# A change to a kernel

A Trainium2 kernel in Tile for eight cores. Each change is traced through the code before it is run; then its result is given, and at the end why.

## The inputs

From the reference program:

~~~python
D_MODEL = 1024
BATCH = 1
SEQ = 1024
DEPTH = 1
CONV_WIDTH = D_MODEL // 2
CONV_KERNEL = 31
N_HEADS = 8
HEAD_DIM = 64
ATT_WIDTH = N_HEADS * HEAD_DIM
N_BRANCH = 2
D_FF = -(-8 * D_MODEL // (3 * 256)) * 256
IN_COLS = 2 * CONV_WIDTH + 3 * ATT_WIDTH + N_BRANCH * D_MODEL
Q_BLOCK = 128
EPS = 1e-6
kernel_name = "hybrid_conformer_stickbreaking_block"
_drawn_inputs = setup_float32
def setup_float32(seed: int = 0) -> dict:
    key = jax.random.key(0)
    ks = jax.random.split(key, 20)
    D = D_MODEL
    return {
        "x": _normal(ks[0], (BATCH, SEQ, D), 1.0),
        "c": _normal(ks[1], (BATCH, D), 1.0),
        "ada_w": _normal(ks[2], (DEPTH, D, 6 * D), D ** -0.5),
        "ada_b": _normal(ks[3], (DEPTH, 6 * D), 0.02),
        "pre_mix_g": 1.0 + _normal(ks[4], (DEPTH, D), 0.02),
        "post_mix_g": 1.0 + _normal(ks[5], (DEPTH, D), 0.02),
        "pre_ffn_g": 1.0 + _normal(ks[6], (DEPTH, D), 0.02),
        "post_ffn_g": 1.0 + _normal(ks[7], (DEPTH, D), 0.02),
        "w_in": _normal(ks[8], (DEPTH, D, IN_COLS), D ** -0.5),
        "conv_w": _normal(ks[9], (DEPTH, CONV_KERNEL, CONV_WIDTH), CONV_KERNEL ** -0.5),
        "conv_b": _normal(ks[10], (DEPTH, CONV_WIDTH), 0.02),
        "conv_ln_g": 1.0 + _normal(ks[11], (DEPTH, CONV_WIDTH), 0.02),
        "conv_ln_b": _normal(ks[12], (DEPTH, CONV_WIDTH), 0.02),
        "w_conv_out": _normal(ks[13], (DEPTH, CONV_WIDTH, D), CONV_WIDTH ** -0.5),
        "w_att_out": _normal(ks[14], (DEPTH, ATT_WIDTH, D), ATT_WIDTH ** -0.5),
        "w_o": _normal(ks[15], (DEPTH, D, D), D ** -0.5),
        "w_ffn_in": _normal(ks[16], (DEPTH, D, 2 * D_FF), D ** -0.5),
        "w_ffn_out": _normal(ks[17], (DEPTH, D_FF, D), D_FF ** -0.5),
    }
def setup_float32(seed=0):
    import zlib
    import numpy as np
    out = dict(_drawn_inputs(seed))
    spreads = {}
    factors = {'pre_mix_g': 4.644,
     'post_mix_g': 4.761,
     'pre_ffn_g': 4.712,
     'post_ffn_g': 23.298,
     'conv_b': 6.61,
     'conv_ln_g': 25.892,
     'conv_ln_b': 26.178}
    for name, (base, spread) in spreads.items():
        noise = np.random.default_rng([zlib.crc32(name.encode()), seed]).standard_normal(out[name].shape)
        drawn = base * np.exp(spread * noise) if base else spread * noise
        out[name] = __import__('jax').numpy.asarray(drawn.astype(out[name].dtype))
    for name, factor in factors.items():
        out[name] = (out[name] * factor).astype(out[name].dtype)
    return out
def setup_inputs():
    return {k: jnp.asarray(v).astype(jnp.bfloat16) for k, v in setup_float32(0).items()}
~~~

## The kernel

This version passes the check below. Lines that stand in the diff are not repeated here, as marked.

~~~python
from contextlib import ExitStack
from concourse import bass, mybir
from concourse.alu_op_type import AluOpType as ALU
from concourse.masks import make_identity
AF = mybir.ActivationFunctionType
BF = mybir.dt.bfloat16
F32 = mybir.dt.float32
I32 = mybir.dt.int32
# ... lines 9 to 16 stand in the diff
    pe, dve, act, pool_e, sp = nc.tensor, nc.vector, nc.scalar, nc.gpsimd, nc.sync
    SYNC = mybir.DependencyInfo(mybir.DependencyClass.Sync, mybir.DependencyReason.DATA)
    sb = es.enter_context(tc.sbuf_pool(name="sb", bufs=1))
    ps = es.enter_context(tc.psum_pool(name="ps", bufs=1))
    def T(name, shape, dt=BF, pool=None, **kw):
# ... lines 22 to 37 stand in the diff
    def bc(dst, src, **kw):
        i = nsem[0]
        nsem[0] += 1
        inc = cc.remote_dma_broadcast_einops(dst, src, remote_sem=cc.sems[i], **kw)
# ... lines 42 to 278 stand in the diff
        p = P([128, 512], tag="sm", bufs=1)
        for d in range(2):
# ... lines 281 to 350 stand in the diff
            a = T(f"aS{m}", [128, 512], pool=lp, tag=f"aS{m}", bufs=1)
# ... lines 352 to 378 stand in the diff
~~~

## The check

Each version is built for the chip and then run in the instruction-level simulator with its race detector on. The run must end, and the outputs must be finite and agree with the reference within bounds. A version can fail by a data race, a semaphore race, a deadlock, NaN or inf, wrong values, a read of memory that it has not written, or a refusal by the build. The simulator fills memory that was never written with NaN and refuses most reads of bytes that still belong to an earlier tile. Tile gives a tile its slot at its first write; tiles of one tag take their slots in the order in which the code first writes them, while other ready work may be reordered; a deadlock over slots is found when the kernel is built.

## Change 1, to the kernel above

~~~diff
--- before.py
+++ after.py
@@ -9,8 +9,9 @@
 GR = [list(range(8))]
 EPS = 1e-6
 NEG = -239616.0
+ALLC = ("core_a", "core_b", "hbm")
 def input_shard_spec():
-    return {}
+    return {"ada_w": (None, ALLC, None), "c": (None, ALLC)}
 def kernel(tc, ins, outs):
     nc = tc.nc
     es = ExitStack()
@@ -22,16 +23,15 @@
         return (pool or sb).tile(shape, dt, name=name, **kw)
     def P(shape, dt=F32, tag="mm", bufs=4, name=None):
         return ps.tile(shape, dt, name=name or tag, tag=tag, bufs=bufs)
-    mod1 = T("mod1", [128, 8, 2], F32)
-    mod2 = T("mod2", [128, 8, 4], F32)
+    mod1 = T("mod1", [128, 8, 16], F32)
+    mod2 = T("mod2", [128, 8, 32], F32)
     hA = [T(f"hA{h}", [128, 8, 8, 64]) for h in range(2)]
     h2A = [T(f"h2A{h}", [128, 8, 8, 64]) for h in range(2)]
     gR = [[T(f"gR{h}{i}", [128, 8, 64]) for i in range(2)] for h in range(2)]
     cR = [T(f"cR{h}", [128, 4, 64]) for h in range(2)]
     oR = [T(f"oR{h}", [128, 4, 64]) for h in range(2)]
     aR = [T(f"aR{h}", [128, 22, 64]) for h in range(2)]
-    FD = [nc.dram_tensor(f"FD{h}", [8, 128, 512], BF) for h in range(2)]
-    dsts = [mod1[:], mod2[:]] + [t[:] for t in hA + h2A + cR + oR + aR] + [t[:] for g in gR for t in g] + [t[:, :, :] for t in FD]
+    dsts = [mod1[:], mod2[:]] + [t[:] for t in hA + h2A + cR + oR + aR] + [t[:] for g in gR for t in g]
     NS = 24
     cc = es.enter_context(tc.collective(replica_groups=GR, shared_outs=dsts, sems=NS))
     nsem = [0]
@@ -42,237 +42,366 @@
         cc.wait_inc(cc.sems[i], inc, acquire=[dst])
     early = tc.sbuf_pool(name="early", bufs=1)
     ep = early.__enter__()
+    es.enter_context(tc.manual_schedule())
+    warm = T("warm", [128, 512])
+    dve.memset(warm[:], 0.0)
+    act.activation(warm[:, 0:1], warm[:, 0:1], AF.Sigmoid)
+    c1 = T("c1", [1, 128])
+    sp.dma_start(out=c1[:], in_=ins["c"][:, :])
+    ada1 = T("ada1", [128, 2048], pool=ep)
+    sp.dma_start(out=ada1[:], in_=ins["ada_w"][0][:, 0:2048])
     pid = sp.partition_id()
-    c8 = T("c8", [8, 128])
-    sp.dma_start(out=c8[:], in_=ins["c"][0].rearrange("(k p) -> k p", p=128))
-    ada1 = T("ada1", [128, 8, 256], pool=ep)
-    sp.dma_start(out=ada1[:], in_=ins["ada_w"][0].rearrange("(k p) c -> p k c", p=128)[:, :, bass.ds(pid * 256, 256)])
-    xh = [T(f"xh{h}", [128, 512]) for h in range(2)]
-    for h in range(2):
-        for d in range(2):
-            sp.dma_start(out=xh[h][64 * d:64 * d + 64, :], in_=ins["x"][0][bass.ds(pid * 64 + h * 512, 64), d * 512:(d + 1) * 512])
+    xh = T("xh", [128, 2, 512])
+    for d in range(2):
+        sp.dma_start(out=xh[64 * d:64 * d + 64], in_=ins["x"][0].rearrange("(h t) c -> t h c", h=2)[bass.ds(pid * 64, 64), :, d * 512:(d + 1) * 512])
     prm = T("prm", [128, 128])
     dve.memset(prm[:], 0.0)
-    sp.dma_start(out=prm[0:48, :], in_=ins["ada_b"][0].rearrange("(k p) -> k p", p=128))
+    act.dma_start(out=prm[0:48, :], in_=ins["ada_b"][0].rearrange("(k p) -> k p", p=128))
     for i, n in enumerate(["pre_mix_g", "post_mix_g", "pre_ffn_g", "post_ffn_g"]):
-        sp.dma_start(out=prm[48 + 8 * i:56 + 8 * i, :], in_=ins[n][0].rearrange("(k p) -> k p", p=128))
+        act.dma_start(out=prm[48 + 8 * i:56 + 8 * i, :], in_=ins[n][0].rearrange("(k p) -> k p", p=128))
     W = ins["w_in"][0].rearrange("(k p) c -> p k c", p=128)
     wi = T("wi", [128, 8, 576], pool=ep)
-    for i, base in ((0, 1024), (1, 1536), (2, 2048), (3, 0), (4, 512)):
-        sp.dma_start(out=wi[:, :, 64 * i:64 * i + 64], in_=W[:, :, bass.ds(pid * 64 + base, 64)])
-    for i, base in enumerate((2560, 3584)):
-        sp.dma_start(out=wi[:, :, 320 + 128 * i:448 + 128 * i], in_=W[:, :, bass.ds(pid * 128 + base, 128)])
-    for i, n in enumerate(["conv_ln_g", "conv_ln_b"]):
-        for f in range(4):
-            sp.dma_start(out=prm[80 + 4 * i + f:81 + 4 * i + f, :].rearrange("o (r p) -> o r p", r=8),
-                         in_=ins[n].rearrange("o (r f p) -> o f r p", f=4, p=16)[:, f])
-    for i in range(2):
-        sp.dma_start(out=prm[88:89, 64 * i:64 * i + 64], in_=ins["conv_b"][0:1, bass.ds(pid * 64, 64)])
-    cw = T("cw", [16, 2, 64])
-    dve.memset(cw[:], 0.0)
-    sp.dma_start(out=cw[0:15], in_=ins["conv_w"][0].rearrange("t c -> t c")[0:30].rearrange("(i two) c -> i two c", two=2)[:, :, bass.ds(pid * 64, 64)])
-    sp.dma_start(out=cw[15:16, 0, :], in_=ins["conv_w"][0][30:31, bass.ds(pid * 64, 64)])
-    ada2 = T("ada2", [128, 8, 512], pool=ep)
+    WSEG = ((1024, 64, 0), (1536, 64, 64), (2048, 64, 128), (0, 64, 192), (512, 64, 256), (2560, 128, 320), (3584, 128, 448))
+    def load_w(i):
+        base, n, o = WSEG[i]
+        return sp.dma_start(out=wi[:, :, o:o + n], in_=W[:, :, bass.ds(pid * n + base, n)])
+    def gate(dma, key):
+        tc.add_manual_dep(dma.ins, marks[key].ins.name, SYNC, reason="pace")
+    marks = {}
     ident = T("ident", [128, 128])
     make_identity(nc, ident[:])
-    identf = T("identf", [64, 64], F32)
-    dve.tensor_copy(identf[:], ident[0:64, 0:64])
+    mask = T("mask", [128, 128])
+    pool_e.memset(mask[:], NEG)
+    pool_e.affine_select(out=mask[:], in_=mask[:], compare_op=ALU.is_ge, fill=0.0, base=0, pattern=[[1, 128]], channel_multiplier=-1)
     id2 = T("id2", [128, 64])
     dve.tensor_tensor(id2[:], ident[:, 0:64], ident[:, 64:128], ALU.add)
     pairM = T("pairM", [128, 2, 64], F32)
     dve.tensor_copy(pairM[:], id2[:].unsqueeze(1).to_broadcast([128, 2, 64]))
-    zer = T("zer", [128, 1024])
-    dve.memset(zer[:], 0.0)
-    mask = T("mask", [128, 128])
-    dve.memset(mask[:], NEG)
-    pool_e.affine_select(out=mask[:], in_=mask[:], compare_op=ALU.is_ge, fill=0.0, base=0, pattern=[[1, 128]], channel_multiplier=-1)
     ones = T("ones", [128, 128])
     dve.memset(ones[:], 1.0)
     onesd = T("onesd", [128, 128])
     dve.memset(onesd[:], 1.0 / 512)
-    def rsqrt_col(ss, p, n):
-        v = T("rv", [128, 1], F32, tag="rv", bufs=4)
-        w = T("rw", [128, 1], F32, tag="rw", bufs=4)
-        y = T("ry", [128, 1], F32, tag="ry", bufs=4)
-        t = T("rt", [128, 1], F32, tag="rt", bufs=4)
-        dve.tensor_scalar(v[:p], ss, 1.0 / n, EPS, ALU.mult, ALU.add)
-        dve.tensor_scalar(w[:p], v[:p], -0.5, 0.0, ALU.mult, ALU.add)
-        dve.tensor_scalar(y[:p].bitcast(I32), v[:p].bitcast(I32), -0.5, 1597463007.0, ALU.mult, ALU.add)
+    identf = T("identf", [64, 64], F32)
+    pool_e.tensor_copy(identf[:], ident[0:64, 0:64])
+    zer = T("zer", [128, 1024])
+    pool_e.memset(zer[:], 0.0)
+    U2 = T("U2", [128, 1056])
+    pool_e.memset(U2[:], 0.0)
+    Rb = [T(f"Rb{i}", [128, 1032]) for i in range(2)]
+    for r in Rb:
+        pool_e.memset(r[:], 1.0)
+    def rsqrt_cols(ss, p, n, m=1):
+        w = T("rw", [128, 2], F32, tag="rw", bufs=4)
+        y = T("ry", [128, 2], F32, tag="ry", bufs=4)
+        t = T("rt", [128, 2], F32, tag="rt", bufs=4)
+        w, y, t = w[:p, 0:m], y[:p, 0:m], t[:p, 0:m]
+        dve.tensor_scalar(w, ss, -0.5 / n, -0.5 * EPS, ALU.mult, ALU.add)
+        dve.tensor_scalar(y.bitcast(I32), w.bitcast(I32), -0.5, 519526879.0, ALU.mult, ALU.add)
         for _ in range(2):
-            dve.scalar_tensor_tensor(t[:p], y[:p], w[:p], y[:p], ALU.mult, ALU.mult)
-            dve.scalar_tensor_tensor(y[:p], t[:p], 1.5, y[:p], ALU.add, ALU.mult)
+            if m == 1:
+                dve.scalar_tensor_tensor(t, y, w, y, ALU.mult, ALU.mult)
+            else:
+                dve.tensor_tensor(t, y, y, ALU.mult)
+                dve.tensor_tensor(t, t, w, ALU.mult)
+            dve.scalar_tensor_tensor(y, t, 1.5, y, ALU.add, ALU.mult)
         return y
-    junk = [T(f"junk{i}", [128, 512]) for i in range(2)]
-    jn = [0]
-    def row_rstd(src, n=1024):
-        ss = T("ss", [128, 1], F32, tag="ss", bufs=4)
-        jn[0] ^= 1
-        act.activation(junk[jn[0]][:], src, AF.Square, accum_out=ss[:])
+    junk = T("junk", [128, 512])
+    def sq_sum(src, ss):
+        act.activation(junk[:], src, AF.Square, accum_out=ss)
+    def pair_rstd(ss, m=1):
         sm = P([128, 8], tag="sm", bufs=1)
-        pe.matmul(sm[:, 0:1], lhsT=pairM[:].rearrange("p a b -> p (a b)"), rhs=ss[:], start=True, stop=True)
-        return rsqrt_col(sm[:, 0:1], 128, n)
-    def to_T(xs, A, B, dst):
+        pe.matmul(sm[:, 0:m], lhsT=pairM[:].rearrange("p a b -> p (a b)"), rhs=ss, start=True, stop=True)
+        return rsqrt_cols(sm[:, 0:m], 128, 1024, m)
+    def to_T(xs):
         tr = P([128, 4, 2, 64], BF, tag="tr", bufs=1)
         for kk in range(4):
             pe.transpose(tr[:, kk].rearrange("p d t -> p (d t)"), xs[:, kk * 128:(kk + 1) * 128], ident[:])
-        tmp = T("tTmp", [128, 2, 4, 64], F32, tag="tTmp", bufs=1)
-        dve.tensor_tensor(tmp[:], tr[:].rearrange("p k d t -> p d k t"),
+        return tr
+    def affine_T(tr, A, B, dst):
+        tmp = T("tTmp", [128, 2, 4, 64], tag="tTmp", bufs=1)
+        dve.tensor_tensor(tmp[:], tr.rearrange("p k d t -> p d k t"),
                           A.rearrange("p (d k) -> p d k", d=2).unsqueeze(3).to_broadcast([128, 2, 4, 64]), ALU.mult)
-        dve.tensor_tensor(dst.rearrange("p (d k) t -> p d k t", d=2), tmp[:],
-                          B.rearrange("p (d k) -> p d k", d=2).unsqueeze(3).to_broadcast([128, 2, 4, 64]), ALU.add)
-    cps = P([128, 8], BF, tag="sm", bufs=1)
-    pe.transpose(cps[:], c8[:], ident[0:8, 0:8])
-    csg = T("csg", [128, 8], F32)
-    act.activation(csg[:], cps[:], AF.Sigmoid)
-    cT = T("cT", [128, 8])
-    dve.tensor_tensor(cT[:], cps[:], csg[:], ALU.mult)
+        return dve.tensor_tensor(dst.rearrange("p (d k) t -> p d k t", d=2), tmp[:],
+                                 B.rearrange("p (d k) -> p d k", d=2).unsqueeze(3).to_broadcast([128, 2, 4, 64]), ALU.add)
+    cps = P([128, 2], BF, tag="sm", bufs=1)
+    pe.transpose(cps[:, 0:1], c1[:], ident[0:1, 0:1])
+    csg = T("csg", [128, 1], F32)
+    act.activation(csg[:], cps[:, 0:1], AF.Sigmoid)
+    cT = T("cT", [128, 1])
+    dve.tensor_tensor(cT[:], cps[:, 0:1], csg[:], ALU.mult)
     def modvec(ada, nch, dst, nm):
-        mp = P([128, 8], tag="sm", bufs=1)
+        mp = P([128, 32], tag="sm", bufs=1)
         for j in range(nch):
-            for k in range(8):
-                pe.matmul(mp[:, j:j + 1], lhsT=ada[:, k, j * 128:(j + 1) * 128], rhs=cT[:, k:k + 1], start=k == 0, stop=k == 7)
+            pe.matmul(mp[:, j:j + 1], lhsT=ada[:, j * 128:(j + 1) * 128], rhs=cT[:], start=True, stop=True)
         m = T(nm, [128, nch], F32)
-        dve.tensor_copy(m[:], mp[:, 0:nch])
+        marks[nm] = dve.tensor_copy(m[:], mp[:, 0:nch])
         bc(dst[:], m[:], repeat="R p f -> S p R f")
-    modvec(ada1, 2, mod1, "mo1")
-    xs1 = []
+    def modsum(src, o, n):
+        dve.tensor_reduce(md[:, o:o + n], src[:].rearrange("p r m -> p m r"), mybir.AxisListType.X, ALU.add)
+        dve.tensor_tensor(md[:, o:o + n], md[:, o:o + n], pT[:, o:o + n], ALU.add)
+    modvec(ada1, 16, mod1, "mo1")
+    load_w(0)
+    load_w(1)
+    pps = P([128, 128], BF, tag="ys", bufs=1)
+    pe.transpose(pps[:], prm[:], ident[:])
+    pT = T("pT", [128, 96], F32)
+    dve.tensor_copy(pT[:], pps[:, 0:96])
+    ssx = T("ssx", [128, 2], F32)
     for h in range(2):
-        rs = row_rstd(xh[h][:])
+        sq_sum(xh[:, h, :], ssx[:, h:h + 1])
+    rs = pair_rstd(ssx[:], 2)
+    trx = []
+    for h in range(2):
         xs = T(f"xs1{h}", [128, 512], pool=ep)
-        dve.tensor_scalar(xs[:], xh[h][:], rs[:], 0.0, ALU.mult, ALU.add)
-        xs1.append(xs)
-    pps = P([128, 128], BF, tag="sm", bufs=1)
-    pe.transpose(pps[:], prm[:], ident[:])
-    pT = T("pT", [128, 128], F32)
-    dve.tensor_copy(pT[:], pps[:])
+        dve.tensor_scalar(xs[:], xh[:, h, :], rs[:, h:h + 1], 0.0, ALU.mult, ALU.add)
+        tr = to_T(xs)
+        t = T(f"xT{h}", [128, 4, 2, 64], pool=ep)
+        act.activation(t[:], tr[:], AF.Copy)
+        trx.append(t)
+    for i in (2, 3, 4):
+        gate(load_w(i), "mo1")
     md = T("md", [128, 48], F32)
-    dve.tensor_tensor(md[:, 0:16], mod1[:].rearrange("p r j -> p (r j)"), pT[:, 0:16], ALU.add)
+    modsum(mod1, 0, 16)
     A1 = T("A1", [128, 8], F32)
     dve.scalar_tensor_tensor(A1[:], md[:, 8:16], 1.0, pT[:, 48:56], ALU.add, ALU.mult)
     for h in range(2):
         ht = T(f"hT{h}", [128, 8, 64])
-        to_T(xs1[h][:], A1[:], md[:, 0:8], ht[:])
+        marks["hT", h] = affine_T(trx[h][:], A1[:], md[:, 0:8], ht[:])
         bc(hA[h][:], ht[:], repeat="R p k t -> S p R k t")
-    cwp = P([128, 16], BF, tag="sm", bufs=1)
-    pe.transpose(cwp[:], cw[:].rearrange("i a c -> i (a c)"), ident[0:16, 0:16])
-    cwT = T("cwT", [128, 16])
+    for i in (5, 6):
+        gate(load_w(i), ("hT", 1))
+    pr2 = T("pr2", [16, 128])
+    dve.memset(pr2[:], 0.0)
+    for i, n in enumerate(["conv_ln_g", "conv_ln_b"]):
+        for f in range(4):
+            act.dma_start(out=pr2[4 * i + f:4 * i + f + 1, :].rearrange("o (r p) -> o r p", r=8),
+                          in_=ins[n].rearrange("o (r f p) -> o f r p", f=4, p=16)[:, f])
+    for i in range(2):
+        sp.dma_start(out=pr2[8:9, 64 * i:64 * i + 64], in_=ins["conv_b"][0:1, bass.ds(pid * 64, 64)])
+    cw = T("cw", [16, 2, 64])
+    dve.memset(cw[:], 0.0)
+    sp.dma_start(out=cw[0:15], in_=ins["conv_w"][0][0:30].rearrange("(i two) c -> i two c", two=2)[:, :, bass.ds(pid * 64, 64)])
+    sp.dma_start(out=cw[15:16, 0, :], in_=ins["conv_w"][0][30:31, bass.ds(pid * 64, 64)])
+    wps = P([128, 512], bufs=2)
+    for i in range(9):
+        w_ = pe.matmul(wps[:], lhsT=warm[:, 0:128], rhs=warm[:], start=True, stop=True)
+        if i == 0:
+            gate(w_, ("hT", 0))
+    cwp = P([128, 32], BF, tag="sm", bufs=1)
+    pe.transpose(cwp[:, 0:16], cw[:].rearrange("i a c -> i (a c)"), ident[0:16, 0:16])
+    pe.transpose(cwp[:, 16:32], pr2[:], ident[0:16, 0:16])
+    cwT = T("cwT", [128, 32])
     dve.tensor_copy(cwT[:], cwp[:])
+    cpar = T("cpar", [128, 16], F32)
+    dve.tensor_copy(cpar[:], cwp[:, 16:32])
     Dg = T("Dg", [128, 16, 64])
-    dve.tensor_tensor(Dg[:], id2[:].unsqueeze(1).to_broadcast([128, 16, 64]), cwT[:].unsqueeze(2).to_broadcast([128, 16, 64]), ALU.mult)
+    dve.tensor_tensor(Dg[:], id2[:].unsqueeze(1).to_broadcast([128, 16, 64]), cwT[:, 0:16].unsqueeze(2).to_broadcast([128, 16, 64]), ALU.mult)
+    AD = ins["ada_w"][0]
+    ada2 = T("ada2", [128, 4096], pool=ep)
+    wco = T("wco", [128, 4, 1024])
+    wao = T("wao", [128, 4, 1024])
+    wo = T("wo", [128, 8, 1024])
+    wf = T("wf", [128, 8, 704])
+    wfoA = T("wfoA", [128, 9, 1024])
+    wfo = [wfoA[:, F, :] for F in range(9)]
+    FI = ins["w_ffn_in"][0].rearrange("(k p) c -> p k c", p=128)
+    FO = ins["w_ffn_out"][0].rearrange("(r f p) c -> f r p c", f=22, p=16)
+    WO = ins["w_o"][0].rearrange("(k p) c -> p k c", p=128)
+    loads = []
+    def ld(dst, src):
+        loads.append(lambda: sp.dma_start(out=dst, in_=src))
+    for i in range(4):
+        ld(ada2[:, 1024 * i:1024 * i + 1024], AD[:, 2048 + 1024 * i:3072 + 1024 * i])
+    for t, n in ((wco, "w_conv_out"), (wao, "w_att_out")):
+        src = ins[n][0].rearrange("(r f p) c -> f r p c", f=4, p=16)
+        for f in range(4):
+            ld(t[:, f, :], src[f])
+    for k in range(8):
+        ld(wo[:, k, :], WO[:, k, :])
+    for k in range(4):
+        for i in range(2):
+            ld(wf[:, 2 * k:2 * k + 2, 352 * i:352 * i + 352], FI[:, 2 * k:2 * k + 2, bass.ds(pid * 352 + 2816 * i, 352)])
+    for F in range(9):
+        ld(wfo[F], FO[F])
+    def pace(inst, n=1):
+        for _ in range(n):
+            if loads:
+                d = loads.pop(0)()
+                tc.add_manual_dep(d.ins, inst.ins.name, SYNC, reason="pace")
     qT = T("qT", [64, 1024])
     kT = T("kT", [64, 1024])
     vt = T("vt", [128, 8, 64])
-    U2 = T("U2", [128, 1056])
-    dve.memset(U2[:], 0.0)
-    marks = {}
-    def mmK(out, h, c0, c1):
+    def mm8(out, w, c0, c1, src, n=1):
         for k in range(8):
-            i = pe.matmul(out, lhsT=wi[:, k, c0:c1], rhs=hA[h][:, :, k, :], start=k == 0, stop=k == 7)
+            i = pe.matmul(out, lhsT=w[:, k, c0:c1], rhs=src[:, :, k, :], start=k == 0, stop=k == 7)
+            if k % 4 == 3:
+                pace(i, n)
+            if k == 3:
+                yield
         return i
-    def proj_qk(h):
-        p = P([128, 512])
-        marks["qk", h] = mmK(p[:], h, 0, 128)
+    def proj_qk(h, n=1):
+        p = P([128, 512], bufs=2)
+        yield from mm8(p[:], wi, 0, 128, hA[h], n)
         act.activation(qT[:, h * 512:(h + 1) * 512], p[0:64, :], AF.Copy)
-        dve.tensor_copy(kT[:, h * 512:(h + 1) * 512], p[64:128, :])
-    def proj_v(h):
-        p = P([128, 4, 64])
+        act.activation(kT[:, h * 512:(h + 1) * 512], p[64:128, :], AF.Copy)
+        yield
+    def proj_v(h, n=1):
+        p = P([128, 4, 64], bufs=2)
         for b in range(4):
             for k in range(8):
                 for g in range(2):
                     i = pe.matmul(p[64 * g:64 * g + 64, b, :], lhsT=hA[h][:, 2 * b + g, k, :], rhs=wi[:, k, 128:192], start=k == 0, stop=k == 7)
-        marks["v", h] = i
+        pace(i, n)
         dve.tensor_copy(vt[:, 4 * h:4 * h + 4, :], p[:])
-    def proj_u(h):
-        p = P([128, 512])
-        marks["u", h] = mmK(p[:], h, 192, 320)
+    def proj_u(h, n=1):
+        p = P([128, 512], bufs=2)
+        yield from mm8(p[:], wi, 192, 320, hA[h], n)
         sg = T("usg", [64, 512], tag="usg", bufs=1)
         act.activation(sg[:], p[64:128, :], AF.Sigmoid)
         o = 30 + h * 512
         dve.tensor_tensor(U2[0:64, o:o + 512], p[0:64, :], sg[:], ALU.mult)
         dve.tensor_copy(U2[64:128, o - 1:o + 511], U2[0:64, o:o + 512])
-    def proj_g(h, i):
-        p = P([128, 512])
-        marks["g%d" % i, h] = mmK(p[:], h, 320 + 128 * i, 448 + 128 * i)
+        yield
+    def proj_g(h, i, n=1):
+        p = P([128, 512], bufs=2)
+        yield from mm8(p[:], wi, 320 + 128 * i, 448 + 128 * i, hA[h], n)
         gs = T(f"gS{h}{i}", [128, 512], pool=ep)
         act.activation(gs[:], p[:], AF.Sigmoid)
         bc(gR[h][i][:], gs[:], rearrange="R p (S t) -> S p R t", sizes=dict(t=64))
+        yield
     def conv(h):
-        p = P([128, 256], tag="ys", bufs=1)
+        p = P([128, 256], bufs=2)
         for i in range(16):
             for g in range(2):
                 c0 = h * 512 + g * 256 + 2 * i
-                pe.matmul(p[64 * g:64 * g + 64, :], lhsT=Dg[:, i, :], rhs=U2[:, c0:c0 + 256], start=i == 0, stop=i == 15)
+                m = pe.matmul(p[64 * g:64 * g + 64, :], lhsT=Dg[:, i, :], rhs=U2[:, c0:c0 + 256], start=i == 0, stop=i == 15)
+        pace(m, 2)
         cs = T("cS", [64, 512], tag="cS", bufs=2)
         for g in range(2):
-            dve.tensor_scalar(cs[:, g * 256:(g + 1) * 256], p[64 * g:64 * g + 64, :], pT[64 * g:64 * g + 64, 88:89], 0.0, ALU.add, ALU.add)
+            act.activation(cs[:, g * 256:(g + 1) * 256], p[64 * g:64 * g + 64, :], AF.Identity, bias=cpar[64 * g:64 * g + 64, 8:9])
         bc(cR[h][:], cs[:], rearrange="R (f p) (S t) -> S (R p) f t", sizes=dict(p=16, t=64))
-    Rb = [T(f"Rb{i}", [128, 1032]) for i in range(2)]
-    for r in Rb:
-        dve.memset(r[:], 1.0)
-    def attention(h):
-        o = P([64, 512], tag="o2", bufs=1)
-        for b in range(4 * h, 4 * h + 4):
-            L = (b + 1) * 128
-            nb = T("nb", [128, 1024], F32, tag="nb", bufs=2)
-            be = T("be", [128, 1024], tag="be", bufs=2)
-            for s0 in range(0, L, 512):
-                w = min(512, L - s0)
-                z = P([128, 512])
-                last = s0 + w == L
-                pe.matmul(z[:, 0:w], lhsT=qT[:, b * 128:(b + 1) * 128], rhs=kT[:, s0:s0 + w], start=True, stop=not last)
-                if last:
-                    pe.matmul(z[:, w - 128:w], lhsT=ident[:], rhs=mask[:], start=False, stop=True)
-                act.activation(nb[:, s0:s0 + w], z[:, 0:w], AF.Sigmoid, scale=-0.125)
-                act.activation(be[:, s0:s0 + w], z[:, 0:w], AF.Sigmoid, scale=0.125)
-            r = Rb[b % 2]
-            dve.tensor_tensor_scan(r[:, 2:L + 1][:, ::-1], nb[:, 1:L][:, ::-1], zer[:, 1:L], 1.0, ALU.mult, ALU.add)
-            dve.tensor_tensor(be[:, 0:L], be[:, 0:L], r[:, 2:L + 2], ALU.mult)
-            tr = P([128, 1024], BF, tag="tr", bufs=1)
-            for j in range(b + 1):
-                pe.transpose(tr[:, j * 128:(j + 1) * 128], be[:, j * 128:(j + 1) * 128], ident[:])
-            aT = T("aT", [128, 1024], tag="aT", bufs=2)
-            act.activation(aT[:, 0:L], tr[:, 0:L], AF.Copy)
-            for j in range(b + 1):
-                pe.matmul(o[:, (b % 4) * 128:(b % 4 + 1) * 128], lhsT=vt[:, j, :], rhs=aT[:, j * 128:(j + 1) * 128], start=j == 0, stop=j == b)
-        os_ = T("oS", [64, 512], tag="oS", bufs=2)
-        dve.tensor_copy(os_[:], o[:])
-        bc(oR[h][:], os_[:], rearrange="R (f p) (S t) -> S (R p) f t", sizes=dict(p=16, t=64))
-    def gate(dma, key):
-        tc.add_manual_dep(dma.ins, marks[key].ins.name, SYNC, reason="pace")
-    proj_qk(0)
-    proj_v(0)
-    attention(0)
-    proj_u(0)
-    conv(0)
-    proj_g(0, 0)
-    proj_g(0, 1)
-    proj_qk(1)
-    proj_v(1)
-    proj_u(1)
-    conv(1)
-    proj_g(1, 0)
-    proj_g(1, 1)
-    AD = ins["ada_w"][0].rearrange("(k p) c -> p k c", p=128)
-    gate(sp.dma_start(out=ada2[:], in_=AD[:, :, bass.ds(pid * 512 + 2048, 512)]), ("qk", 0))
-    wco = T("wco", [128, 4, 1024])
-    wao = T("wao", [128, 4, 1024])
-    for t, n, key in ((wco, "w_conv_out", ("u", 0)), (wao, "w_att_out", ("g0", 0))):
-        src = ins[n][0].rearrange("(r f p) c -> f r p c", f=4, p=16)
+    nbt, bet, aTt, ot = {}, {}, {}, {}
+    def att_z(b):
+        L = (b + 1) * 128
+        nb = T("nb", [128, 1024], F32, tag="nb", bufs=2)
+        be = T("be", [128, 1024], tag="be", bufs=2)
+        for s0 in range(0, L, 512):
+            w = min(512, L - s0)
+            z = P([128, 512], tag="z", bufs=2)
+            last = s0 + w == L
+            pe.matmul(z[:, 0:w], lhsT=qT[:, b * 128:(b + 1) * 128], rhs=kT[:, s0:s0 + w], start=True, stop=not last)
+            if last:
+                pe.matmul(z[:, w - 128:w], lhsT=ident[:], rhs=mask[:], start=False, stop=True)
+            act.activation(nb[:, s0:s0 + w], z[:, 0:w], AF.Sigmoid, scale=-0.125)
+            act.activation(be[:, s0:s0 + w], z[:, 0:w], AF.Sigmoid, scale=0.125)
+        r = Rb[b % 2]
+        dve.tensor_tensor_scan(r[:, 2:L + 1][:, ::-1], nb[:, 1:L][:, ::-1], zer[:, 1:L], 1.0, ALU.mult, ALU.add)
+        dve.tensor_tensor(be[:, 0:L], be[:, 0:L], r[:, 2:L + 2], ALU.mult)
+        bet[b] = be
+    def att_tr(b):
+        L = (b + 1) * 128
+        tr = P([128, 1024], BF, tag="tr", bufs=1)
+        for j in range(b + 1):
+            pe.transpose(tr[:, j * 128:(j + 1) * 128], bet[b][:, j * 128:(j + 1) * 128], ident[:])
+        aTt[b] = T("aT", [128, 1024], tag="aT", bufs=2)
+        act.activation(aTt[b][:, 0:L], tr[:, 0:L], AF.Copy)
+    def att_av(b):
+        h = b // 4
+        if b % 4 == 0:
+            ot[h] = P([64, 512], tag="o", bufs=1)
+        for j in range(b + 1):
+            pe.matmul(ot[h][:, (b % 4) * 128:(b % 4 + 1) * 128], lhsT=vt[:, j, :], rhs=aTt[b][:, j * 128:(j + 1) * 128], start=j == 0, stop=j == b)
+        if b % 4 == 3:
+            os_ = T("oS", [64, 512], tag="oS", bufs=2)
+            act.activation(os_[:], ot[h][:], AF.Copy)
+            bc(oR[h][:], os_[:], rearrange="R (f p) (S t) -> S (R p) f t", sizes=dict(p=16, t=64))
+    x2 = [T(f"x2{h}", [128, 512], F32) for h in range(2)]
+    ggb = []
+    def ln(h, res):
+        u = cR[h]
+        sm = P([128, 64], tag="sm", bufs=1)
         for f in range(4):
-            gate(sp.dma_start(out=t[:, f, :], in_=src[f]), key)
-    wo = T("wo", [128, 8, 1024])
-    for k in range(4):
-        gate(sp.dma_start(out=wo[:, 2 * k:2 * k + 2, :], in_=ins["w_o"][0].rearrange("(k p) c -> p k c", p=128)[:, 2 * k:2 * k + 2]),
-             ("g1", 0) if k < 2 else ("qk", 1))
-    wf = T("wf", [128, 8, 704])
-    FI = ins["w_ffn_in"][0].rearrange("(k p) c -> p k c", p=128)
-    for i in range(2):
-        gate(sp.dma_start(out=wf[:, :, 352 * i:352 * i + 352], in_=FI[:, :, bass.ds(pid * 352 + 2816 * i, 352)]), ("u", 1))
-    modvec(ada2, 4, mod2, "mo2")
-    dve.tensor_tensor(md[:, 16:48], mod2[:].rearrange("p r j -> p (r j)"), pT[:, 16:48], ALU.add)
+            pe.matmul(sm[:], lhsT=onesd[:], rhs=u[:, f, :], start=f == 0, stop=f == 3)
+        xc = T("xc", [128, 4, 64], F32, tag="xc", bufs=2)
+        dve.tensor_tensor(xc[:], u[:], sm[:].unsqueeze(1).to_broadcast([128, 4, 64]), ALU.subtract)
+        sq = T("sq", [128, 4, 64], tag="sq", bufs=1)
+        act.activation(sq[:], xc[:], AF.Square)
+        yield
+        sm = P([64, 1], tag="sm", bufs=1)
+        for f in range(4):
+            pe.matmul(sm[:], lhsT=sq[:, f, :], rhs=ones[:, 0:1], start=f == 0, stop=f == 3)
+        rs = rsqrt_cols(sm[:], 64, 512)
+        yield
+        sm = P([128, 64], tag="sm", bufs=1)
+        pe.matmul(sm[:], lhsT=rs.to_broadcast([64, 128]), rhs=identf[:], start=True, stop=True)
+        dve.tensor_tensor(xc[:], xc[:], sm[:].unsqueeze(1).to_broadcast([128, 4, 64]), ALU.mult)
+        yl = T("yl", [128, 4, 64], tag="yl", bufs=1)
+        for f in range(4):
+            dve.tensor_scalar(yl[:, f, :], xc[:, f, :], cpar[:, f:f + 1], cpar[:, 4 + f:5 + f], ALU.mult, ALU.add)
+        sg = T("ysg", [128, 4, 64], tag="ysg", bufs=1)
+        act.activation(sg[:], yl[:], AF.Sigmoid)
+        uc = T("uc", [128, 4, 64], tag="uc", bufs=2)
+        dve.tensor_tensor(uc[:], yl[:], sg[:], ALU.mult)
+        res.append(uc)
+        yield
+    def branch(h, i, wt, r, res):
+        p = P([128, 8, 64], tag="ys", bufs=1)
+        for m in range(8):
+            for f in range(4):
+                j = pe.matmul(p[:, m, :], lhsT=wt[:, f, m * 128:(m + 1) * 128], rhs=r[:, f, :], start=f == 0, stop=f == 3)
+            if m == 3:
+                yield
+        pace(j)
+        m_ = T(f"mg{i}", [128, 8, 64], tag=f"mg{i}", bufs=2)
+        dve.tensor_tensor(m_[:], p[:], gR[h][i][:], ALU.mult)
+        res.append(m_)
+        yield
+    def ystage(h, mm):
+        mg = T("mg", [128, 8, 64], tag="mg", bufs=1)
+        dve.tensor_tensor(mg[:], mm[0][:], mm[1][:], ALU.add)
+        yo = P([128, 512], tag="ys", bufs=1)
+        for k in range(8):
+            for d in range(2):
+                j = pe.matmul(yo[64 * d:64 * d + 64, :], lhsT=mg[:, k, :], rhs=wo[:, k, d * 512:(d + 1) * 512], start=k == 0, stop=k == 7)
+        pace(j)
+        ss = T("ss", [128, 1], F32, tag="ss", bufs=4)
+        sq_sum(yo[:], ss[:])
+        yield
+        rs = pair_rstd(ss[:])
+        dve.scalar_tensor_tensor(x2[h][:], yo[:], rs, ggb[0][:], ALU.mult, ALU.mult)
+        dve.tensor_tensor(x2[h][:], x2[h][:], xh[:, h, :], ALU.add)
+        ss = T("ss", [128, 1], F32, tag="ss", bufs=4)
+        sq_sum(x2[h][:], ss[:])
+        yield
+        rs = pair_rstd(ss[:])
+        xs = T("xs2", [128, 512], tag="xs2", bufs=1)
+        dve.tensor_scalar(xs[:], x2[h][:], rs, 0.0, ALU.mult, ALU.add)
+        yield
+        tr = to_T(xs)
+        ht = T(f"h2T{h}", [128, 8, 64])
+        affine_T(tr[:], A2[:], md[:, 24:32], ht[:])
+        bc(h2A[h][:], ht[:], repeat="R p k t -> S p R k t")
+        yield
+    def go(*gs):
+        for g in gs:
+            if callable(g):
+                g()
+            elif isinstance(g, tuple):
+                g[0](*g[1:])
+            else:
+                next(g, None)
+    qk0, u0, ga0, gb0 = proj_qk(0, 1), proj_u(0, 2), proj_g(0, 0, 2), proj_g(0, 1, 2)
+    qk1, u1, ga1, gb1 = proj_qk(1, 1), proj_u(1), proj_g(1, 0), proj_g(1, 1)
+    ucs, mgs = [[], []], [[], []]
+    L0, L1 = ln(0, ucs[0]), ln(1, ucs[1])
+    go(qk0, qk0, (proj_v, 0), (att_z, 0), (att_z, 1), u0, u0, (att_z, 2), (att_tr, 0), (att_tr, 1))
+    go(ga0, (att_z, 3), ga0, (att_av, 0), (att_av, 1), (conv, 0), (att_tr, 2), gb0, (att_tr, 3), gb0, (att_av, 2))
+    modvec(ada2, 32, mod2, "mo2")
+    go((att_av, 3))
+    go(qk1, qk1, L0, (proj_v, 1), (att_z, 4), L0, u1, L0, u1)
+    modsum(mod2, 16, 32)
     A2 = T("A2", [128, 8], F32)
     dve.scalar_tensor_tensor(A2[:], md[:, 32:40], 1.0, pT[:, 64:72], ALU.add, ALU.mult)
-    ggb = []
     for i, (m0, g0) in enumerate(((16, 56), (40, 72))):
         g = T(f"gg{i}", [128, 8])
         dve.tensor_tensor(g[:], md[:, m0:m0 + 8], pT[:, g0:g0 + 8], ALU.mult)
@@ -281,70 +410,29 @@
             for kk in range(4):
                 pe.matmul(p[64 * d:64 * d + 64, kk * 128:(kk + 1) * 128], lhsT=g[:, 4 * d + kk:4 * d + kk + 1].to_broadcast([128, 64]), rhs=ident[:], start=True, stop=True)
         gb = T(f"ggb{i}", [128, 512])
-        dve.tensor_copy(gb[:], p[:])
+        act.activation(gb[:], p[:], AF.Copy)
         ggb.append(gb)
+    yc0 = branch(0, 0, wco, ucs[0][0], mgs[0])
+    ya0 = branch(0, 1, wao, oR[0], mgs[0])
+    go(yc0, (att_z, 5), yc0, (att_tr, 4), ya0, ya0, (att_av, 4))
+    Y0 = ystage(0, mgs[0])
+    go((conv, 1), (att_z, 6), Y0, (att_tr, 5), ga1, Y0, (att_av, 5), ga1, L1, Y0, (att_z, 7), (att_tr, 6), gb1, L1, Y0, (att_av, 6), gb1, L1)
+    yc1 = branch(1, 0, wco, ucs[1][0], mgs[1])
+    go(yc1, yc1, (att_tr, 7))
     early.__exit__(None, None, None)
     lp = es.enter_context(tc.sbuf_pool(name="late", bufs=1, reuse_waits="tile"))
-    wfoA = T("wfoA", [128, 11, 1024])
-    wfoB = T("wfoB", [128, 11, 1024], pool=lp)
-    wfo = [(wfoA if F < 11 else wfoB)[:, F if F < 11 else F - 11, :] for F in range(22)]
-    FO = ins["w_ffn_out"][0].rearrange("(r f p) c -> f r p c", f=22, p=16)
-    for F in range(11):
-        gate(sp.dma_start(out=wfo[F], in_=FO[F]), ("g1", 1))
-    x2 = [T(f"x2{h}", [128, 512], F32) for h in range(2)]
-    def ystage(h):
-        u = cR[h]
-        sm = P([128, 3, 64], tag="ys", bufs=1)
-        for f in range(4):
-            pe.matmul(sm[:, 0, :], lhsT=onesd[:], rhs=u[:, f, :], start=f == 0, stop=f == 3)
-        xc = T("xc", [128, 4, 64], F32, tag="xc", bufs=1)
-        dve.tensor_tensor(xc[:], u[:], sm[:, 0, :].unsqueeze(1).to_broadcast([128, 4, 64]), ALU.subtract)
-        sq = T("sq", [128, 4, 64], tag="sq", bufs=1)
-        act.activation(sq[:], xc[:], AF.Square)
-        for f in range(4):
-            pe.matmul(sm[0:64, 1, 0:1], lhsT=sq[:, f, :], rhs=ones[:, 0:1], start=f == 0, stop=f == 3)
-        rs = rsqrt_col(sm[0:64, 1, 0:1], 64, 512)
-        pe.matmul(sm[:, 2, :], lhsT=rs[0:64, :].to_broadcast([64, 128]), rhs=identf[:], start=True, stop=True)
-        dve.tensor_tensor(xc[:], xc[:], sm[:, 2, :].unsqueeze(1).to_broadcast([128, 4, 64]), ALU.mult)
-        yl = T("yl", [128, 4, 64], F32, tag="yl", bufs=1)
-        for f in range(4):
-            dve.tensor_scalar(yl[:, f, :], xc[:, f, :], pT[:, 80 + f:81 + f], pT[:, 84 + f:85 + f], ALU.mult, ALU.add)
-        sg = T("ysg", [128, 4, 64], F32, tag="ysg", bufs=1)
-        act.activation(sg[:], yl[:], AF.Sigmoid)
-        uc = T("uc", [128, 4, 64], tag="uc", bufs=1)
-        dve.tensor_tensor(uc[:], yl[:], sg[:], ALU.mult)
-        mm = []
-        for i, (wt, r) in enumerate(((wco, uc), (wao, oR[h]))):
-            p = P([128, 8, 64])
-            for m in range(8):
-                for f in range(4):
-                    pe.matmul(p[:, m, :], lhsT=wt[:, f, m * 128:(m + 1) * 128], rhs=r[:, f, :], start=f == 0, stop=f == 3)
-            m_ = T(f"mg{i}", [128, 8, 64], tag=f"mg{i}", bufs=1)
-            dve.tensor_tensor(m_[:], p[:], gR[h][i][:], ALU.mult)
-            mm.append(m_)
-        mg = T("mg", [128, 8, 64], tag="mg", bufs=1)
-        dve.tensor_tensor(mg[:], mm[0][:], mm[1][:], ALU.add)
-        yo = P([128, 512], tag="ys", bufs=1)
-        for k in range(8):
-            for d in range(2):
-                marks["y", h] = pe.matmul(yo[64 * d:64 * d + 64, :], lhsT=mg[:, k, :], rhs=wo[:, k, d * 512:(d + 1) * 512], start=k == 0, stop=k == 7)
-        rs = row_rstd(yo[:])
-        dve.scalar_tensor_tensor(x2[h][:], yo[:], rs[:], ggb[0][:], ALU.mult, ALU.mult)
-        dve.tensor_tensor(x2[h][:], x2[h][:], xh[h][:], ALU.add)
-        rs = row_rstd(x2[h][:])
-        xs = T("xs2", [128, 512], tag="xs2", bufs=1)
-        dve.tensor_scalar(xs[:], x2[h][:], rs[:], 0.0, ALU.mult, ALU.add)
-        ht = T(f"h2T{h}", [128, 8, 64])
-        to_T(xs[:], A2[:], md[:, 24:32], ht[:])
-        bc(h2A[h][:], ht[:], repeat="R p k t -> S p R k t")
+    wfoB = T("wfoB", [128, 13, 1024], pool=lp)
+    for F in range(9, 22):
+        wfo.append(wfoB[:, F - 9, :])
+        ld(wfo[F], FO[F])
+    go((att_av, 7))
     def ffn_in(h):
         for m, M in enumerate((128, 128, 96)):
-            pg = P([128, 512])
-            for k in range(8):
-                pe.matmul(pg[0:M, :], lhsT=wf[:, k, m * 128:m * 128 + M], rhs=h2A[h][:, :, k, :], start=k == 0, stop=k == 7)
-            pu = P([128, 512])
-            for k in range(8):
-                marks["f%d" % m, h] = pe.matmul(pu[0:M, :], lhsT=wf[:, k, 352 + m * 128:352 + m * 128 + M], rhs=h2A[h][:, :, k, :], start=k == 0, stop=k == 7)
+            pg = P([128, 512], bufs=2)
+            yield from mm8(pg[0:M, :], wf, m * 128, m * 128 + M, h2A[h], 2)
+            yield
+            pu = P([128, 512], tag="z", bufs=2)
+            yield from mm8(pu[0:M, :], wf, 352 + m * 128, 352 + m * 128 + M, h2A[h], 2)
             sg = T("fsg", [128, 512], tag="fsg", bufs=2)
             act.activation(sg[0:M], pg[0:M, :], AF.Sigmoid)
             dve.tensor_tensor(sg[0:M], pg[0:M, :], sg[0:M], ALU.mult)
@@ -352,27 +440,34 @@
             dve.tensor_tensor(a[0:M], pu[0:M, :], sg[0:M], ALU.mult)
             nf = M // 16
             bc(aR[h][:, 8 * m:8 * m + nf, :], a[0:M], rearrange="R (f p) (S t) -> S (R p) f t", sizes=dict(p=16, t=64))
+            yield
     def ffn_out(h):
-        y = P([128, 512])
+        y = P([128, 512], tag="o", bufs=1)
         for F in range(22):
             for d in range(2):
                 pe.matmul(y[64 * d:64 * d + 64, :], lhsT=aR[h][:, F, :], rhs=wfo[F][:, d * 512:(d + 1) * 512], start=F == 0, stop=F == 21)
-        rs = row_rstd(y[:])
+            if F in (7, 15):
+                yield
+        ss = T("ss", [128, 1], F32, tag="ss", bufs=4)
+        sq_sum(y[:], ss[:])
+        yield
+        rs = pair_rstd(ss[:])
         t = T("fo", [128, 512], F32, tag="fo", bufs=1)
-        dve.scalar_tensor_tensor(t[:], y[:], rs[:], ggb[1][:], ALU.mult, ALU.mult)
+        dve.scalar_tensor_tensor(t[:], y[:], rs, ggb[1][:], ALU.mult, ALU.mult)
         fs = T("fs", [128, 512], tag="fs", bufs=2)
         dve.tensor_tensor(fs[:], t[:], x2[h][:], ALU.add)
-        bc(FD[h][:, :, :], fs[:], repeat="R p f -> S R p f")
-        dst = outs[0][0].rearrange("(h r j) (d c) -> h d r j c", h=2, r=8, d=2)
+        F_ = hA[h][:].rearrange("p r k t -> p r (k t)")
+        bc(F_, fs[:], repeat="R p f -> S p R f")
+        dst = outs[0][0].rearrange("(h r j) (d c) -> h d j r c", h=2, r=8, d=2)
         for d in range(2):
-            sp.dma_start(out=dst[h, d], in_=FD[h][:, 64 * d:64 * d + 64, :])
-    ystage(0)
-    attention(1)
-    for F in range(11, 22):
-        gate(sp.dma_start(out=wfo[F], in_=FO[F]), ("y", 0))
-    ffn_in(0)
-    ystage(1)
-    ffn_out(0)
-    ffn_in(1)
-    ffn_out(1)
+            sp.dma_start(out=dst[h, d], in_=F_[64 * d:64 * d + 64])
+        yield
+    ya1 = branch(1, 1, wao, oR[1], mgs[1])
+    f0, f1 = ffn_in(0), ffn_in(1)
+    go(f0, f0, ya1, ya1, f0, f0)
+    Y1 = ystage(1, mgs[1])
+    go(Y1, f0, f0, Y1, f0, f0, Y1, f0, f0, Y1, f0, f0)
+    assert not loads, len(loads)
+    o0, o1 = ffn_out(0), ffn_out(1)
+    go(o0, o0, o0, f1, o0, *[f1] * 11, o1, o1, o1, o1)
     es.close()
~~~

### Trace

1. Hunks in order.
 - Spec: `ada_w` and `c` are sharded eight ways on their 1024 axis.
 - Tiles: `mod1` becomes [128,8,16] and `mod2` [128,8,32]. `FD` is gone.
 - Setup: `manual_schedule` is entered. Loads are split and gated. A new `rsqrt_cols`, partial-sum `modvec` and `modsum` appear.
 - Middle: weight loads go through a `loads` list drained by `pace`. Projections, LN, branches and `ystage` become generators, and attention becomes `att_z/att_tr/att_av`. PSUM tags are now mm 2, z 2, sm, ys, tr, o.
 - Tail: `wfoA` has 9 rows and `wfoB` 13. The final exchange lands in `hA`. The order is fixed by `go` lists.

2. Modulation. Each core holds 128 rows of `ada_w` and 128 values of `c`. `modvec` forms 16 (later 32) one-column products, each `start=True, stop=True`. The Trainium skill's PSUM page says such a start clears bits over the bank, not data, so finished columns survive. The partials go to `mod1[:, r, :]`, and `modsum` reduces over r, then adds the bias. Any mapping of shards to cores gives the same sum, because both inputs use one spec. Columns 0:16 and 16:48 match `md`. Closed.

3. `pe.transpose(cps[:, 0:1], c1[:], ident[0:1, 0:1])` writes one bf16 column. Does the odd count hit foreign bytes? The PSUM page says a lone last slot is paired with zero in its word; `cps` is [128,2], so that half-word is its own and is never read. Closed by `cps = P([128, 2], BF...)`.

4. `rsqrt_cols`. w = -0.5(ss/n+EPS), with signed bits -2^31+B and B = bits(v)-2^23. Then -0.5·bits = 2^30-B/2. The usual constant 1597463007, less 4194304 and 1073741824, is 519526879, as written. Newton: t = w·y², y = (t+1.5)y, in both the m=1 and m=2 forms. Correct.

5. Parameters. `pT` keeps 96 columns and reads reach 80. `cpar` has gains in 0:4, biases in 4:8 and conv_b in 8, matching rows 0–3, 4–7 and 8 of `pr2`. The bias slice `cpar[64 * g:64 * g + 64, 8:9]` starts on the same partition as its PSUM input. `yl` and `tTmp` in bf16 cost rounding only.

6. Are the paced loads written before they are read? The list holds ada2 4, wco 4, wao 4, wo 8, wf 8, wfoA 9: 37. Pops: qk0 2, v0 3, u0 7, ga0 11, conv0 13, gb0 17. `modvec(ada2...)` needs 4: present. Then qk1 19, v1 20, u1 22; `yc0` needs wco through 8: present. yc0 23, ya0 24 (wao through 12 present), conv1 26; `Y0` needs wo through 20: present. Y0 27, ga1 29, gb1 31, yc1 32; `f0` needs wf through 28: present. Thirteen more make 50. `f0` can pop 24, and ya1 and Y1 one each: 58, so `assert not loads` holds before `ffn_out`.

7. Generator trips. `ffn_in` yields 4 times per m, 12 in all. f0 is advanced 4+8 times and f1 1+11. `ln` gets 3 steps, `ystage` 4, `branch` 2 and `ffn_out` 4. `ucs[0][0]` and `ucs[1][0]` are indexed after the third `ln` step. Every `bc` is therefore traced before its reader. Semaphores: mod 2, hA 2, gR 4, cR 2, oR 2, h2A 2, aR 6, final 2: 22 of 24.

8. PSUM. 2+2+1+1+1+1 = 8 banks. Tiles held across a yield: `yo` (ys) over Y0's first yield, with conv (mm), att_z, att_tr and ga1 between, and no ys user. `sm` is consumed before each yield. `ot[h]` spans four att_av calls, and `y` follows `ot[1]`. `pg` stays live while `pu` uses z; no att_z remains then. No cycle.

9. SBUF `be` has two slots. The order is att_z 0, att_z 1, att_z 2, att_tr 0, att_tr 1. Does the write of be2 wait on transposes placed after it? ACT stalls at be2's first write until be0 is released. PE needs two z slots for att_z 2, freed by ACT's earlier reads, then goes on to att_tr 0. That transpose needs be0, already multiplied on DVE, and a free `tr`. It runs, be0 is freed and ACT continues; tr1 then waits for the copy of aT0, which ACT reaches. With order kept per engine there is no cycle; only a single global issue order would stop here, and the printed lines do not establish one. Later, z3 follows tr1, z5 follows tr3 and z7 follows tr5: at most two are live. `aT` also stays at two. The remaining doubt sits here.

10. `hA` is reused for the last exchange. Can a peer overwrite `hA[0]` while PE still reads it? The sender's `fs` follows `ffn_out(0)`, which reads `aR[0]` from every core. A peer sends its `aR[0]` after its f0 matmuls, placed on PE after the last projection, gb1. The tensor engine page says matmuls complete in program order, so the reads precede the send. The same chain through `aR[1]` covers `hA[1]`. `F_` is [128,8,512], and the output view h d j r c matches row h·512+64r+j. Closed by the acquire in `bc`.

11. Space, in bytes per partition. Early: ada1 4096, wi 9216, xs1 2048, xT 2048, ada2 8192, gS 4096 = 29696. Late: wfoB 26624 + three aS 3072 = 29696, equal. In `sb`:
 - shared destinations 46080;
 - constants and setup up to `Dg` 21888;
 - wco, wao, wo, wf, wfoA 62464;
 - qT, kT, vt, usg, cS 8192;
 - nb, be, aT, oS 18432;
 - x2 4096; xc, sq, yl, ysg, uc 4608; mg tags 5120; ss 128; xs2, h2T 3072; A2, gg, ggb 2144; fsg, fo, fs 6144.

 That is 182368, and with 29696 it makes 212064, taking small columns as 32 bytes. The SBUF page's usable 208 KiB is about 212,800, so about 700 bytes remain. Tight, yet it fits.

12. Pool reuse. The early tiles' last readers (gb1, its send, mo2) precede the exit, and `reuse_waits="tile"` orders each late tile behind the users of its own bytes. The gates name instructions already traced, and SP's waits point only backwards. `U2` column 541 in the upper half at conv 0 is zero or meets a zero tap.

13. Weighing: no certain fault was found. The riskiest new access is the remote write into `hA`, closed by `aR` causality on PE. The slot wait of step 9 is the residual risk, with the margin of about 700 bytes next. The forecast is a pass, and deadlock is the runner-up.

Verdict before the run: it passes the check (chance of passing: 71 in 100).

### Result

The version passed the check.

## Why change 1 passed

A near version read memory that it had not written, or went out of bounds:

~~~text
concourse.bass_interp.WorkerFailure: Worker process crashed during simulation: 1 (exit code 1), 2 (exit code 1), 6 (exit code 1), 8 (exit code 1)
Worker 1 raised RuntimeError: Attempt to read data for sbuf tensor wfoB_1134 (id: 144) accessed memory that's potentially conflicting with
- ada2_295 (line 23, id: 63)
(The other workers' errors are in this exception's `raised`, and on stderr.)
~~~

From that version to this one:

~~~diff
--- before.py
+++ after.py
@@ -430,8 +430,8 @@
         for m, M in enumerate((128, 128, 96)):
             pg = P([128, 512], bufs=2)
-            yield from mm8(pg[0:M, :], wf, m * 128, m * 128 + M, h2A[h])
+            yield from mm8(pg[0:M, :], wf, m * 128, m * 128 + M, h2A[h], 2)
             yield
             pu = P([128, 512], tag="z", bufs=2)
-            yield from mm8(pu[0:M, :], wf, 352 + m * 128, 352 + m * 128 + M, h2A[h])
+            yield from mm8(pu[0:M, :], wf, 352 + m * 128, 352 + m * 128 + M, h2A[h], 2)
             sg = T("fsg", [128, 512], tag="fsg", bufs=2)
             act.activation(sg[0:M], pg[0:M, :], AF.Sigmoid)
@@ -468,4 +468,5 @@
     Y1 = ystage(1, mgs[1])
     go(Y1, f0, f0, Y1, f0, f0, Y1, f0, f0, Y1, f0, f0)
+    assert not loads, len(loads)
     o0, o1 = ffn_out(0), ffn_out(1)
     go(o0, o0, o0, f1, o0, *[f1] * 11, o1, o1, o1, o1)
~~~

The rule comes from the message and the code. The message shows the simulator refusing a read of bytes that still belong to an earlier tile. In the code a weight load queued by `ld` exists only once `pace` pops it from `loads`. `wfoB` takes the space of the closed `early` pool, where `ada2` lived.

37 loads are queued first, and 32 are popped by the end of `yc1`. The 13 `wfoB` loads make 50, so 18 remain. Before `ffn_out(0)`, `f0` runs six `mm8` calls with two `pace` calls each, and `ya1` and `Y1` pop one each. With the `2` passed to `mm8`, `f0` can pop 24, so the list empties and `assert not loads` holds.

The near version omitted that argument: 32 + 12 + 2 = 46, leaving four. The loads pop in order, so rows 18 to 21 of `wfo`, the last four of `wfoB`, had none traced. `ffn_out(0)` reads all 22 in its first three steps, before `f1` starts and pops the rest. The message names `wfoB_1134` against `ada2_295`. It does not name the row, so those four are the likely reads. The assert would have stopped that version at trace time (not run).

On a chip. No chip run of this version is shown, and a pass in the simulator leaves that open.

The trace in hindsight. The forecast was right. Step 6 decided it: its pops, 32 by `yc1` and up to 58 against 50 loads, recount correctly.

Step 8 is false: "with conv (mm), att_z, att_tr and ga1 between". In the `go` list conv 1 and att_z 6 come before `Y0`'s first step; only att_tr 5 and ga1 stand between. Its list of tiles held across a yield is also incomplete: the projections hold an `mm` tile across `mm8`'s yield, `pu` holds a `z` tile there, and `branch` holds a `ys` tile. The printed order puts no clashing user between. Step 1 is loose too: `proj_v` stays a plain function.

Step 9 is false: "PE needs two z slots for att_z 2". There L is 384, so one `z` tile.

The pass settles for the build and simulator the slot doubt of step 9 and that the tiles of step 11 fit, whose sum recounts to 212064. Step 9 rested on a guess about order in the builder.

To carry over. When weight loads are issued from a queue drained by compute steps, count the pops traced before each reader against the position of the load it needs, above all where the destination reuses a closed pool's space.
